# A change to a kernel

A Trainium2 kernel in raw Bass. Each change is traced through the code before it is run; then its result is given, and at the end why.

## The inputs

From the reference program:

~~~python
D_MODEL = 1024
BATCH = 1
SEQ = 512
DEPTH = 2
N_MIXERS = 2
RMS_EPS = 1e-6
LN_EPS = 1e-5
CHUNK = 128
A_WIDTH = 2 * D_MODEL
A_GROUPS = 8
A_GROUP_DIM = A_WIDTH // A_GROUPS
B_WIDTH = 3 * D_MODEL // 2
B_HEADS = 12
B_HEAD_DIM = B_WIDTH // B_HEADS
CONV_WIDTH = 4
RG_C = 8.0
N_A_LAYERS = (DEPTH + 1) // 2
N_B_LAYERS = DEPTH // 2
DEPTH_2 = 1
N_MEM = 256
EPS = 1e-6
FOX_HEADS = 8
FOX_HEAD_DIM = 64
FOX_WIDTH = FOX_HEADS * FOX_HEAD_DIM
Q_BLOCK = 128
GDN_HEADS = 4
GDN_HEAD_DIM = 128
GDN_WIDTH = GDN_HEADS * GDN_HEAD_DIM
CHUNK_2 = 64
MIX_WIDTH = FOX_WIDTH + GDN_WIDTH
IN_PROJ_SIZES = (FOX_WIDTH, FOX_WIDTH, FOX_WIDTH, FOX_HEADS,
                 GDN_WIDTH, GDN_WIDTH, GDN_WIDTH, GDN_WIDTH, GDN_HEADS, GDN_HEADS)
IN_PROJ_WIDTH = sum(IN_PROJ_SIZES)
SPLIT_POINTS = tuple(np.cumsum(IN_PROJ_SIZES)[:-1].tolist())
MEM_HEADS = 4
MEM_HEAD_DIM = D_MODEL // MEM_HEADS
D_FF = 2816
FFN_RESIDUAL_WEIGHT = 0.5
_drawn_inputs = setup_inputs
def setup_inputs(seed=0):
    out = dict(first_inputs(seed))
    for name, value in second_inputs(seed + 1).items():
        if name != "x":
            out[name + "_2"] = value
    return out
def setup_inputs(seed=0):
    import zlib
    import numpy as np
    out = dict(_drawn_inputs(seed))
    spreads = {}
    factors = {'a_ln_w': 3.056,
     'a_ln_b': 7.842,
     'b_gate_a_b': 8.0,
     'b_gate_x_b': 8.0,
     'ffn1_pre_norm_2': 3.209,
     'ffn1_post_norm_2': 4.552,
     'gdn_out_norm_2': 5.106,
     'mix_post_norm_2': 4.205,
     'mem_pre_norm_2': 4.91,
     'mem_kv_norm_2': 3.409,
     'mem_post_norm_2': 17.773,
     'ffn2_pre_norm_2': 87.209,
     'ffn2_post_norm_2': 158.943}
    for name, (base, spread) in spreads.items():
        noise = np.random.default_rng([zlib.crc32(name.encode()), seed]).standard_normal(out[name].shape)
        drawn = base * np.exp(spread * noise) if base else spread * noise
        out[name] = __import__('jax').numpy.asarray(drawn.astype(out[name].dtype))
    for name, factor in factors.items():
        out[name] = (out[name] * factor).astype(out[name].dtype)
    return out
~~~

## The kernel

This version passes the check below. Parts that the changes do not touch are left out, as marked.

~~~python
from contextlib import ExitStack
import numpy as np
import concourse.bass as bass
from concourse import mybir
F32 = mybir.dt.float32
F32R = mybir.dt.float32r
I32 = mybir.dt.int32
ALU = mybir.AluOpType
ACT = mybir.ActivationFunctionType
AX = mybir.AxisListType
P = 128
SEQ = 512
TOK = SEQ // P
D = 1024
KD = D // P
# ... lines 16 to 22 left out
FOXH, FOXD = 8, 64
GH, GD = 4, 128
# ... lines 25 to 29 left out
RMS_EPS = 1e-6
# ... lines 31 to 33 left out
SLOT = (0, 6, 12, 17)
RMAX = 22
# ... lines 36 to 50 left out
        self.name, self.rounds, self.tiles = name, rounds, tiles
        self.units = UNITS[tiles]
        self.base = 0
    def used(self, r, j):
        return 4 * (self.base + r) + j + 1
# ... lines 56 to 63 left out
PH = {ph.name: ph for ph in PHASES}
def number(phases):
    base = 0
    for ph in phases:
        ph.base = base
        base += ph.rounds
        assert ph.rounds % 2 == 0
def rounds(eng, ph, body, step=None, last_apart=False):
    before = step.n if step else 0
    for parity in range(2):
# ... lines 74 to 126 left out
    def due(self, name, value):
        return self(name), value + self.start.get(name, 0)
class Chain:
    def __init__(self, eng, sem):
        self.eng, self.sem, self.at, self.n = eng, sem, 0, 0
    def __call__(self, instruction):
        instruction.then_inc(self.sem, 1)
        self.at = self.at + 1
        self.n += 1
        self.eng.wait_ge(self.sem, self.at)
def first(r):
    return isinstance(r, int) and r == 0
def build(nc, dram, out, phases=PHASES, dump=None):
# ... lines 140 to 142 left out
    with ctx:
# ... lines 144 to 147 left out
        XH = place("x_hi", 16, [KD, SEQ], F32R)
        XL = place("x_lo", 32, [KD, SEQ], F32R)
        F = place("branch_out", 32, [KD, SEQ])
        YAT = 48
        RAW = place("raw_weights", 144, [2, RMAX, P])
        WH = place("weights_hi", 166, [RMAX, P], F32R)
        WL = place("weights_lo", 177, [RMAX, P], F32R)
        T = place("temps", 188, [7, SEQ])
        RB = place("rms_rows", 202, [SEQ])
        IDENT = place("ident", 204, [P])
        ONES = place("ones", 204.5, [P])
        V_ = place("vecs", 205, [NVEC])
        SM = place("small_cols", 206.5, [64])
        SC = place("scratch_cols", 206.75, [128])
# ... lines 162 to 164 left out
        PS = [ctx.enter_context(nc.psum_tensor(f"bank{i}", [P, SEQ], F32))[:, :] for i in range(8)]
        S = Sems(nc, ctx)
        due = S.due
        units_ready, units_used = S("units_ready"), S("units_used")
# ... lines 169 to 202 left out
        def split_unit(pool, ph, r, j, parity):
            n, at = ph.units[j], sum(ph.units[:j])
            hi, lo = WH[:, SLOT[j]:SLOT[j] + n, :], WL[:, SLOT[j]:SLOT[j] + n, :]
            raw = RAW[:, parity, at:at + n, :]
            if not (isinstance(r, int) and ph.base + r == 0):
                wait(pool, units_used, 4 * (ph.base - 1) + j + 1 + 4 * r)
            nc.gpsimd.tensor_scalar(hi, raw, 1.0, 0.0, ALU.mult, ALU.add).then_inc(S("units_hi"), 1)
            pool.wait_ge(*due("units_hi", 4 * ph.base + j + 1 + 4 * r))
            nc.gpsimd.tensor_tensor(lo, raw, hi.bitcast(F32), ALU.subtract).then_inc(units_ready, 1)
        def loaded(pool, ph, parity, pair):
            pool.wait_ge(*due(f"raw{parity}", pair * 16 + (8 * ph.base + 16 * parity)))
        def pool_split(pool):
            for ph in phases:
# ... lines 216 to 224 left out
                elif ph.name == "mix_out":
                    pool_fox_lo(pool)
                    pool_levels(pool)
# ... lines 228 to 233 stand in the diff
                        loaded(pool, ph, parity, pair)
                    for j in range(4):
                        if very_first:
                            pool.wait_ge(*due(f"raw_first{j}", 16))
                        split_unit(pool, ph, r, j, parity)
# ... lines 239 to 244 stand in the diff
                pe.wait_ge(units_ready, ph.used(r, j))
                for t in range(ph.units[j]):
                    if ready:
                        ready(k)
                    wh, wl = WH[:, SLOT[j] + t, :], WL[:, SLOT[j] + t, :]
# ... lines 250 to 254 left out
        def tile_pair(pe, ph, banks, xh, xl, ready):
            for k in range(KD):
                ready(k)
                for i in range(2):
# ... lines 259 to 261 left out
                    wh, wl = WH[:, SLOT[j] + t, :], WL[:, SLOT[j] + t, :]
# ... lines 263 to 268 left out
        def token_tiles(pe, ph, r, parity, banks, xh, xl, ready=None, free=None):
            for j in range(4):
# ... lines 271 to 275 left out
                wl = WL[:, SLOT[j]:SLOT[j] + 4, :].rearrange("p t n -> p (t n)")
# ... lines 277 to 287 left out
        def pe_sum(pe, name, acc, ps, count=KD, ntok=TOK):
# ... lines 289 to 292 left out
        def pe_spread(pe, name, diag, ps, n=SEQ):
            pe.wait_ge(*due(f"{name}_diag", 1))
            nc.tensor.matmul(ps[:, 0:n], ONES[:, :], diag, start=True, stop=True).then_inc(S(f"{name}_rows"), 1)
        def inverse_root(step, out_, x, scratch):
            y, z, w = scratch
            step(nc.vector.tensor_scalar(y.bitcast(I32), x.bitcast(I32), -0.5, float(0x5F3759DF), ALU.mult, ALU.add))
            step(nc.vector.tensor_scalar(w, x, -0.5, None, ALU.mult))
            for i in range(3):
                step(nc.vector.tensor_tensor(z, y, w, ALU.mult))
                step(nc.vector.tensor_tensor(z, z, y, ALU.mult))
                step(nc.vector.scalar_tensor_tensor(out=out_ if i == 2 else y, in0=z, scalar=1.5, in1=y, op0=ALU.add, op1=ALU.mult))
        def scratch(n):
            return [PS[7][:, 128:128 + n], SC[:, 0:n], SC[:, 32:32 + n]]
        def bank_cols(n, i=0):
            return PS[7][:, 224 + 32 * i:224 + 32 * i + n]
        def dve_column(dve, step, name, ps, width, eps, n=TOK, col=None):
            dve.wait_ge(*due(f"{name}_sum", 1))
# ... lines 310 to 314 left out
        def dve_diag(dve, step, name, diag, n=TOK, at=0):
# ... lines 316 to 320 left out
        def act_split(act, name, k, parity, src, gain, ready, sq_scales=(None,)):
# ... lines 322 to 344 left out
        def act_rows(act, name, ps, dst, n=SEQ):
# ... lines 346 to 407 left out
            def body(r, parity, pair):
                if parity:
                    for i in range(TOK):
                        dve.wait_ge(*due("a_v_free", pair * 4 + (i + 1)))
                        step(nc.vector.bn_stats(BN[:, i, pair, :], A_V[:, i, bass.ds(pair * SEQ, SEQ)]))
# ... lines 413 to 441 left out
            def body(r, parity, pair):
                wait(act, *due("a_tu", r + 1))
                nc.scalar.activation(T[:, 3, :], T[:, 0, :], ACT.Gelu_apprx_tanh).then_inc(S("a_gu"), 1)
                wait(act, *due("a_tg", r + 1))
                nc.scalar.activation(T[:, 4, :], T[:, 1, :], ACT.Tanh, scale=0.5).then_inc(S("a_th"), 1)
                wait(act, *due("a_y", r + 1))
                nc.scalar.activation(A_YH[:, r, :], T[:, 5, :], ACT.Copy).then_inc(S("a_yh"), 1)
# ... lines 449 to 480 left out
            def body(r, parity, pair):
                bank_free(pe, "a_x", r)
                feature_tile(pe, PO, r, range(4), PS[parity], A_YH, A_YL,
                             (lambda k: pe.wait_ge(*due("a_yl", k + 1))) if first(r) else None)
# ... lines 485 to 492 left out
            def body(r, parity, pair):
                dve.wait_ge(units_used, PO.used(r, 3))
                nc.vector.tensor_tensor(X[:, r, :], PS[parity], X[:, r, :], ALU.add).then_inc(S("a_x"), 1)
                dve_split(dve, "s1", r, parity, X[:, r, :], vec("norm1", r), [(PS[5], ACC)])
# ... lines 497 to 652 left out
                nc.vector.scalar_tensor_tensor(out=Y_, in0=THG, scalar=1.0, in1=B_TG[:, parity, :], op0=ALU.add, op1=ALU.mult).then_inc(S("b_sg"), 1)
# ... lines 654 to 715 left out
            def body(r, parity, pair):
                dve.wait_ge(units_used, PBO.used(r, 3))
                nc.vector.tensor_tensor(X[:, r, :], PS[parity], X[:, r, :], ALU.add).then_inc(S("b_x"), 1)
                dve.wait_ge(*due("b_x", r + 1))
                dve_split(dve, "s2", r, parity, X[:, r, :], NG[:, bass.ds(r, 1)], [(PS[4], ACC), (PS[5], ACC2)])
# ... lines 721 to 737 left out
            def body(r, parity, pair):
                wait(act, *due(f"{f}_tg", r + 1))
                nc.scalar.activation(T[:, 2, :], T[:, 0, :], ACT.Silu).then_inc(S(f"{f}_sg"), 1)
                wait(act, *due(f"{f}_y", r + 1))
                nc.scalar.activation(Y_H[:, r, :], T[:, 3, :], ACT.Copy).then_inc(S(f"{f}_yh"), 1)
# ... lines 743 to 756 left out
        def act_branch_tile(act, n, k, parity, src, to=F):
            nc.scalar.activation(to[:, k, :], src, ACT.Copy).then_inc(S(f"{n}_f"), 1)
            if not (isinstance(k, int) and k < 2):
                wait(act, *due(f"{n}_added", k - 1))
            nc.scalar.activation(T[:, parity, :], src, ACT.Square).then_inc(S(f"{n}_sq"), 1)
# ... lines 762 to 771 left out
        def pe_ffn_down(pe, f, n, after=None):
            ph = PH[f"{f}_down"]
            def body(r, parity, pair):
                if first(r):
                    pe.wait_ge(*due(f"{f}_tu", PH[f"{f}_up"].rounds))
                bank_free(pe, f"{n}_sq", r)
                feature_tile(pe, ph, r, range(4), PS[parity], Y_H, Y_L,
                             (lambda k: pe.wait_ge(*due(f"{f}_yl", k + 1))) if first(r) else None)
                if after and isinstance(r, int):
                    after(r)
            rounds(pe, ph, body)
        def act_ffn_down(act, f, n, after=None):
            ph = PH[f"{f}_down"]
            def body(r, parity, pair):
                wait(act, units_used, ph.used(r, 3))
                act_branch_tile(act, n, r, parity, PS[parity])
                if after and isinstance(r, int):
                    after(r)
            rounds(act, ph, body)
        def dve_ffn_down(dve, step, f, n, after=None):
            def body(r, parity, pair):
                dve_branch_tile(dve, n, r, parity)
                if after and isinstance(r, int) and r < 2:
                    after(r)
# ... lines 796 to 798 left out
        def dve_residual(dve, step, n, k, gain, weight, f, pooled=False):
# ... lines 800 to 821 left out
        def dve_join(dve, step, n, gain, weight, nxt, next_gain, bank, f=F, pooled=False):
# ... lines 823 to 829 left out
        def act_join(act, n, nxt, next_gain, before=None, pooled=False):
# ... lines 831 to 935 left out
        PFV, PFQ, PSM, PGQ, PGZ, PMO = (PH[n] for n in ("fox_v", "fox_qk", "small", "gdn_qkv", "gdn_z", "mix_out"))
# ... lines 937 to 939 left out
        GQKV = place("gdn_qkv_t", YAT + 24, [12, SEQ])
        GZ = place("gdn_z_t", YAT + 48, [GH, SEQ])
        R_ = place("token_rows", YAT + 56, [SEQ])
        COLS = place("token_cols", YAT + 58, [TOK, P])
        ZAT = YAT + 64.0625
        G_XB = [place("gdn_xb_a", YAT + 60, [SEQ + 8]), place("gdn_xb_b", ZAT + 28.5, [SEQ + 8])]
# ... lines 946 to 948 left out
        MASKS = place("masks", ZAT + 24, [8, P])
        CM, INC = MASKS[:, 0, :], MASKS[:, 1, :]
        LEVELS = (1, 2, 4, 8, 16, 32)
        F_ROWS, B_ROWS, G_ROWS, E_ROWS = 0, 32, 64, 96
# ... lines 953 to 957 left out
        def pool_mask(pool, i):
            n = [4 * i]
            def done(instruction):
                n[0] += 1
                instruction.then_inc(S("masks"), 1)
                pool.wait_ge(*due("masks", n[0]))
            def keep(m, op, pattern, base, cm, fill=0.0):
                done(nc.gpsimd.affine_select(out=m, in_=m, compare_op=op, fill=fill, base=base, pattern=pattern, channel_multiplier=cm))
            if i < len(LEVELS):
# ... lines 967 to 969 left out
                keep(v, ALU.is_ge, [[-2 * b, P // (2 * b)], [0, 2 * b]], 0, 1)
# ... lines 971 to 978 stand in the diff
                if first(r):
                    pe.wait_ge(*due("f1_sq", KD))
                    pe.wait_ge(*due("mk", KD))
                token_tiles(pe, PFV, r, parity, PS[2:6], XH, XL, lambda k: pe.wait_ge(*due("s3_lo", k + 1)))
# ... lines 983 to 987 left out
            for r in range(2):
                for j in range(4):
                    k = 4 * r + j
                    pe.wait_ge(units_ready, PSM.used(r, j))
                    wh, wl = WH[:, SLOT[j], :], WL[:, SLOT[j], :]
# ... lines 993 to 1004 left out
        NCONV, NTILES = 3 * GH, 4 * GH
# ... lines 1006 to 1025 stand in the diff
            last.then_inc(units_used, 1)
        def dve_mix_read(dve, t):
            ph, r, i = mix_tile(t)
            dve.wait_ge(units_used, ph.used(r, 2 * i + 1))
# ... lines 1030 to 1040 stand in the diff
            for tap in range(3):
                conv = nc.vector.scalar_tensor_tensor(out=acc, in0=G_XB[t % 2][:, 5 + tap:5 + tap + SEQ], scalar=vec("gconv", NCONV * tap + t), in1=acc, op0=ALU.mult, op1=ALU.add)
# ... lines 1043 to 1046 left out
        def dve_mix_gate(dve, t):
            to, x, name = (GQKV[:, t, :], T[:, 2 + t % 2, :], "g_qkv") if t < NCONV else (GZ[:, t - NCONV, :], T[:, 4 + t % 2, :], "g_zs")
            dve.wait_ge(*due("g_th", t + 1))
            nc.vector.scalar_tensor_tensor(out=to, in0=to, scalar=1.0, in1=x, op0=ALU.add, op1=ALU.mult).then_inc(S(name), 1)
# ... lines 1051 to 1055 left out
        def act_mix_end(act, t):
            if t < NCONV:
                act.wait_ge(*due("g_conv", t + 1))
                nc.scalar.activation(GQKV[:, t, :], T[:, 2 + t % 2, :], ACT.Tanh, scale=0.5).then_inc(S("g_th"), 1)
            else:
                act.wait_ge(*due("g_z", t - NCONV + 1))
                nc.scalar.activation(GZ[:, t - NCONV, :], T[:, 4 + t % 2, :], ACT.Tanh, scale=0.5).then_inc(S("g_th"), 1)
# ... lines 1063 to 1135 left out
        STEPS = FOXH * TOK
        def row_of(pe, at, n, i, ps):
            sel = IDENT[at:at + n, at + i:at + i + 1].to_broadcast([n, P])
# ... lines 1139 to 1145 stand in the diff
                        if h >= 1:
                            pe.wait_ge(*due("fx_rowc", h))
                        row_of(pe, F_ROWS, 8, h, PS[7]).then_inc(S("fx_row"), 1)
# ... lines 1149 to 1153 left out
                if 0 <= j < STEPS:
# ... lines 1155 to 1158 left out
                        last = nc.tensor.transpose(PS[2 + j % 2][:, kt * P:(kt + 1) * P], FP[:, j % 2, kt * P:(kt + 1) * P], IDENT[:, :])
# ... lines 1160 to 1167 stand in the diff
                pe.wait_ge(*due("fx_oc", h // 2))
            half = slice(64 * (h % 2), 64 * (h % 2) + 64)
# ... lines 1170 to 1173 left out
        def dve_fox(dve, step):
# ... lines 1175 to 1177 left out
            for i in range(STEPS + 1):
# ... lines 1179 to 1182 left out
                if i < STEPS:
# ... lines 1184 to 1187 left out
                    if i >= 2:
                        dve.wait_ge(*due("fx_e", i - 1))
                    nc.vector.scalar_tensor_tensor(out=s[:, 0:n], in0=PS[i % 2][:, 0:n], scalar=COLS[:, qt, F_ROWS + h:F_ROWS + h + 1], in1=T[:, h % 2, 0:n], op0=ALU.add, op1=ALU.subtract).then_inc(S("fx_sv"), 1)
                    dve.wait_ge(*due("fx_sv", i + 1))
                    step(nc.vector.tensor_tensor(s[:, n - P:n], s[:, n - P:n], CM, ALU.add))
# ... lines 1193 to 1205 stand in the diff
                ph, r = (PGQ, r) if r < PGQ.rounds else (PGZ, r - PGQ.rounds)
                if j == 0:
                    loaded(pool, ph, r % 2, r // 2)
                split_unit(pool, ph, r, j, r % 2)
            for u in range(4):
                unit(u)
            for i in range(STEPS):
# ... lines 1213 to 1222 stand in the diff
                nc.gpsimd.tensor_tensor(XL[:, m, :], FQ[:, m, :], XH[:, m, :].bitcast(F32), ALU.subtract).then_inc(S("fx_lo"), 1)
        def act_fox(act):
            MXC, SUMC = SC[:, 0:32], SC[:, 32:64]
            for i in range(STEPS + 3):
                h, qt = divmod(i, TOK)
                if i < STEPS:
# ... lines 1229 to 1237 left out
                    nc.scalar.activation(FP[:, i % 2, 0:n], FS[:, i % 2, 0:n], ACT.Exp, bias=MXC[:, i:i + 1], accum_out=SUMC[:, i:i + 1]).then_inc(S("fx_e"), 1)
# ... lines 1239 to 1246 stand in the diff
                    act.wait_ge(*due("fx_t", j + 1))
                    if jh >= 2 and jq == 0:
                        act.wait_ge(*due("fx_o", jh - 1))
                    nc.scalar.activation(FPT[:, jh % 2, 0:jq + 1, jq * P:(jq + 1) * P], PS[2 + j % 2][:, 0:(jq + 1) * P].rearrange("p (k q) -> p k q", q=P), ACT.Copy).then_inc(S("fx_pt"), 1)
# ... lines 1251 to 1269 left out
        GR = place("gdn_g_rows", ZAT, [GH, SEQ])
        GC = place("gdn_level", ZAT, [TOK, SEQ])
        GO = place("gdn_o_t", ZAT, [GH, SEQ])
        EG = place("gdn_exp_g", ZAT + 8, [GH, SEQ])
        GKB = place("gdn_k_beta", ZAT + 16, [GH, SEQ])
# ... lines 1275 to 1277 left out
        NC = SM[:, 32:64]
        CE = COLS[:, :, 104:124].rearrange("p t (a h) -> p t a h", h=GH)
        heads = lambda ap: ap.rearrange("p (h c) -> p h c", h=GH)
# ... lines 1281 to 1303 stand in the diff
            nc.vector.tensor_tensor(
# ... lines 1305 to 1332 stand in the diff
                    pe.wait_ge(*due("g_lt1", p - 1))
# ... lines 1334 to 1339 stand in the diff
                    last = nc.tensor.matmul(PS[2 + p % 2][:, h * P:(h + 1) * P], GQKV[:, 4 + h, tile_of(p)], GQKV[:, h, tile_of(p)], start=True, stop=True)
# ... lines 1341 to 1347 left out
        def dve_turned_k(dve, p):
            dve.wait_ge(*due("g_ktt", p + 1))
# ... lines 1350 to 1410 stand in the diff
                for p in range(TOK):
                    if n == 0:
                        pool.wait_ge(*due("g_lt1", p + 1))
                        if p == 0:
                            pool.wait_ge(*due("g_dec", TOK))
                    else:
                        pool.wait_ge(*due("g_u", (n - 1) * TOK + p + 1))
# ... lines 1418 to 1423 stand in the diff
                        nc.gpsimd.tensor_tensor(GQKV[:, h, :], GQKV[:, h, :], EG[:, h, :], ALU.mult).then_inc(S("g_qe"), 1)
# ... lines 1425 to 1511 left out
        def pe_chunks(pe):
# ... lines 1513 to 1529 left out
            for p in range(TOK):
# ... lines 1531 to 1553 left out
                    last = nc.tensor.matmul(PS[2 + p % 2][:, hh], new[:, hh], GAT[:, p, hh], start=p == 0 and h == 0, stop=h == GH - 1)
# ... lines 1555 to 1562 stand in the diff
                last = nc.tensor.matmul(PS[7][:, 4 * h + p:4 * h + p + 1], T[:, p % 2, tile_of(h)], ONES[:, 0:1], start=True, stop=True)
            last.then_inc(S("go_sums"), 1)
# ... lines 1565 to 1570 stand in the diff
                act.wait_ge(*due("g_w", p + 1))
                nc.scalar.activation(GWN[:, p, :], PS[p % 2], ACT.Copy, scale=-1.0).then_inc(S("g_wn"), 1)
                act.wait_ge(*due("g_uraw", p + 1))
                nc.scalar.activation(GU_[:, p, :], PS[2 + p % 2], ACT.Copy).then_inc(S("g_uu"), 1)
            for p in range(TOK):
                act.wait_ge(*due("c_o", p + 1))
                nc.scalar.activation(GO[:, :, tile_of(p)], heads(PS[2 + p % 2]), ACT.Copy).then_inc(S("c_oc"), 1)
# ... lines 1578 to 1616 left out
                nc.vector.tensor_tensor(XL[:, 4 + h, :], T[:, 4 + h % 2, :], XH[:, 4 + h, :].bitcast(F32), ALU.subtract).then_inc(S("mx_lo"), 1)
        PMV, PMQ, PMEMO = (PH[n] for n in ("mem_v", "mem_q", "mem_o"))
        F2 = place("branch_out_2", YAT, [KD, SEQ])
# ... lines 1620 to 1626 left out
        def pe_branch(pe, ph, n, ready=None):
            def body(r, parity, pair):
                for i in range(2):
                    if not (isinstance(r, int) and r < 2):
                        pe.wait_ge(*due(f"{n}_sq", r * 2 + (i - 3)))
                    feature_tile(pe, ph, r, (2 * i, 2 * i + 1), PS[2 * parity + i], XH, XL, ready if first(r) and i == 0 else None)
            rounds(pe, ph, body)
        def act_branch(act, ph, n, to):
            def body(r, parity, pair):
                for i in range(2):
                    wait(act, units_used, ph.used(r, 2 * i + 1))
                    if not (isinstance(r, int) and r == 0):
                        wait(act, *due(f"{n}_added", r * 2 + (i - 1)))
                    nc.scalar.activation(to[:, r * 2 + i, :], PS[2 * parity + i], ACT.Copy).then_inc(S(f"{n}_f"), 1)
                    nc.scalar.activation(T[:, i, :], PS[2 * parity + i], ACT.Square).then_inc(S(f"{n}_sq"), 1)
            rounds(act, ph, body)
        def dve_branch(dve, ph, n):
# ... lines 1644 to 1660 left out
        def dve_mem_prepare(dve):
            dve.wait_ge(*due("mem_in", 32))
            for k in range(KD):
                dve.wait_ge(*due("m2_hi", k + 1))
                nc.vector.scalar_tensor_tensor(out=MXL[:, k, :], in0=MRAW[:, k, :], scalar=vec("mem_kv", k), in1=MXH[:, k, :].bitcast(F32), op0=ALU.mult, op1=ALU.subtract).then_inc(S("m2_lo"), 1)
        def pe_mem_kv(pe):
            def values(r, parity, pair):
                if first(r):
                    pe.wait_ge(*due("m2_lo", KD))
                def free(i):
                    if not (isinstance(r, int) and r < 2):
                        pe.wait_ge(*due("mv", pair * 2 + (i - 1)))
                token_tiles(pe, PMV, r, parity, PS[4:6], MXH, MXL, None, free)
                if first(r):
# ... lines 1675 to 1803 left out
        def _(pe):
# ... lines 1805 to 1814 left out
            if reached("mix_out"):
# ... lines 1816 to 1818 left out
# ... lines 1819 to 1825 stand in the diff
                pe_branch(pe, PMEMO, "mo", lambda k: pe.wait_ge(*due("ma_lo", k + 1)))
# ... lines 1827 to 1839 left out
        def _(act):
# ... lines 1841 to 1855 left out
            if reached("mix_out"):
# ... lines 1857 to 1859 left out
# ... lines 1860 to 1866 stand in the diff
                act_branch(act, PMEMO, "mo", F2)
                act_rows(act, "mo", PS[6], RB[:, :])
# ... lines 1869 to 1875 left out
        def _(dve):
# ... lines 1877 to 1891 left out
            if reached("mix_out"):
# ... lines 1893 to 1895 left out
# ... lines 1896 to 1902 stand in the diff
                dve_branch(dve, PMEMO, "mo")
# ... lines 1904 to 1917 left out
def _cols(w, m):
    k = w.shape[0] // P
# ... lines 1920 to 1925 stand in the diff
# ... lines 1926 to 1929 left out
def layout(i):
# ... lines 1931 to 1947 left out
    FOX, GDN = FOXH * FOXD, GH * GD
    at = np.cumsum([0, FOX, FOX, FOX, FOXH, GDN, GDN, GDN, GDN, GH, GH])
    part = [w[:, at[n]:at[n + 1]] for n in range(10)]
# ... lines 1951 to 1954 left out
    a["small"] = _cols(small, 0).reshape(P, 2, 4 * P).transpose(1, 0, 2)
# ... lines 1956 to 1962 stand in the diff
    a["mem_q"], a["mem_o"] = _tiles(i["mem_w_q_2"][0], pairs), _tiles(i["mem_w_o_2"][0], pairs)
# ... lines 1964 to 1990 left out
~~~

## The check

Each version is built for the chip and then run in the instruction-level simulator with its race detector on. The run must end, and the outputs must be finite and agree with the reference within bounds. A version can fail by a data race, a semaphore race, a deadlock, NaN or inf, wrong values, a read of memory that it has not written, or a refusal by the build. The simulator fills memory that was never written with NaN and refuses most reads of bytes that still belong to an earlier tile.

## Change 1, to the kernel above

~~~diff
--- before.py
+++ after.py
@@ -228,6 +228,9 @@
                     pool_gates(pool)
                 elif ph.name == "ffn2_up":
                     after_first = lambda: pool_residuals(pool, "mo", "mem_post", 1.0, F2)
+                if ph.name == "mix_out":
+                    pool_mix_out(pool)
+                    continue
                 def body(r, parity, pair, ph=ph, after_first=after_first):
                     very_first = isinstance(r, int) and ph.base + r == 0
                     if not very_first:
@@ -239,6 +242,14 @@
                     if first(r) and after_first:
                         after_first()
                 rounds(pool, ph, body)
+        def pool_mix_out(pool):
+            def body(r, parity, pair):
+                if first(r):
+                    return
+                loaded(pool, PMO, parity, pair)
+                for j in range(4):
+                    split_unit(pool, PMO, r, j, parity)
+            rounds(pool, PMO, body)
         def feature_tile(pe, ph, r, js, ps, xh, xl, ready=None):
             k, last_k = 0, sum(ph.units[j] for j in js) - 1
             for j in js:
@@ -971,8 +982,8 @@
                 keep(v, ALU.is_ge, [[2 * b, P // (2 * b)], [0, 2 * b]], b - 1, -1)
                 keep(v, ALU.is_ge, [[0, P // (2 * b)], [1, 2 * b]], -b, 0)
                 return
-            done(nc.gpsimd.memset(INC, 1.0))
-            keep(INC, ALU.is_ge, [[1, P]], 0, -1)
+            done(nc.gpsimd.memset(INC, 0.0))
+            keep(INC, ALU.is_ge, [[1, P]], 0, -1, fill=-1e30)
         N_MASKS = 4 * len(LEVELS) + 2
         def pe_mix_in(pe):
             def fox_v(r, parity, pair):
@@ -1006,20 +1017,23 @@
         def mix_tile(t):
             r, i = divmod(t, 2)
             return (PGQ, r, i) if t < NCONV else (PGZ, r - NCONV // 2, i)
+        def mix_bank(t):
+            return PS[5 + t % 2] if t < NCONV else PS[5 if t % 2 == 0 else 0]
         def pe_mix_half(pe, t, half):
             ph, r, i = mix_tile(t)
             if half == 0 and t == 0:
                 pe.wait_ge(*due("cols", 1))
-            if half == 0 and t >= 2:
-                if t - 1 <= NCONV:
-                    pe.wait_ge(*due("g_xb", t - 1))
-                else:
-                    pe.wait_ge(*due("g_z", t - 1 - NCONV))
+            if half == 0 and 2 <= t <= NCONV:
+                pe.wait_ge(*due("g_xb", t - 1))
+            elif half == 0 and t == NCONV + 1:
+                pe.wait_ge(*due("fx_sv", STEPS))
+            elif half == 0 and t > NCONV:
+                pe.wait_ge(*due("g_z", t - 1 - NCONV))
             j = 2 * i + half
             pe.wait_ge(units_ready, ph.used(r, j))
             for q in range(4):
                 k = 4 * half + q
-                wh, wl, ps = WH[:, SLOT[j] + q, :], WL[:, SLOT[j] + q, :], PS[5 + t % 2]
+                wh, wl, ps = WH[:, SLOT[j] + q, :], WL[:, SLOT[j] + q, :], mix_bank(t)
                 nc.tensor.matmul(ps, wh, XH[:, k, :], start=k == 0, stop=False)
                 nc.tensor.matmul(ps, wl, XH[:, k, :], start=False, stop=False)
                 last = nc.tensor.matmul(ps, wh, XL[:, k, :], start=False, stop=k == KD - 1)
@@ -1030,11 +1044,11 @@
             if t < NCONV:
                 if t >= 2:
                     dve.wait_ge(*due("g_conv", t - 1))
-                nc.vector.tensor_tensor(G_XB[t % 2][:, 8:8 + SEQ], PS[5 + t % 2], RB[:, :], ALU.mult).then_inc(S("g_xb"), 1)
+                nc.vector.tensor_tensor(G_XB[t % 2][:, 8:8 + SEQ], mix_bank(t), RB[:, :], ALU.mult).then_inc(S("g_xb"), 1)
             else:
                 if t >= NCONV + 2:
                     dve.wait_ge(*due("g_zs", t - NCONV - 1))
-                nc.vector.tensor_tensor(T[:, 4 + t % 2, :], PS[5 + t % 2], RB[:, :], ALU.mult).then_inc(S("g_z"), 1)
+                nc.vector.tensor_tensor(T[:, 4 + t % 2, :], mix_bank(t), RB[:, :], ALU.mult).then_inc(S("g_z"), 1)
         def dve_mix_taps(dve, t):
             dve.wait_ge(*due("g_c0", t + 1))
             acc = T[:, 2 + t % 2, :]
@@ -1139,7 +1153,7 @@
             return nc.tensor.matmul(ps, sel, R_[at:at + n, :], start=True, stop=True)
         def pe_fox(pe):
             pe.wait_ge(*due("fk", PFQ.rounds))
-            for i in range(STEPS + 5):
+            for i in range(STEPS + 2):
                 h, qt = divmod(i, TOK)
                 if i < STEPS:
                     if qt == 0:
@@ -1160,8 +1174,14 @@
                     last.then_inc(S("fx_t"), 1)
                 if i >= 8 and qt == 0:
                     fox_out(pe, h - 2)
-                if i < 2 * NTILES:
+                if i < 2 * NCONV:
                     pe_mix_half(pe, *divmod(i, 2))
+                elif i > 2 * NCONV:
+                    if i <= STEPS:
+                        pe_square_sums(pe, i - 2 * NCONV - 1)
+                    if i >= STEPS:
+                        pe_mix_half(pe, NCONV, i - STEPS)
+            fox_out(pe, FOXH - 1)
         def fox_out(pe, h):
             pe.wait_ge(*due("fx_pt", TOK * (h + 1)))
             if h >= 2 and h % 2 == 0:
@@ -1193,13 +1213,12 @@
                     step(nc.vector.reduce_max(MXC[:, i:i + 1], s[:, 0:n], axis=AX.X))
                     nc.vector.tensor_scalar(MXC[:, i:i + 1], MXC[:, i:i + 1], -1.0, None, ALU.mult).then_inc(S("fx_nm"), 1)
                 t = i // 2
-                if i % 2 == 0 and 0 <= t - 2 < NTILES:
+                if i % 2 == 0 and 0 <= t - 2 < NCONV:
                     dve_mix_gate(dve, t - 2)
-                if i % 2 and t < NTILES:
+                if i % 2 and t < NCONV:
                     dve_mix_read(dve, t)
                 elif i % 2 == 0 and 1 <= t <= NCONV:
                     dve_mix_taps(dve, t - 1)
-            dve_mix_gate(dve, NTILES - 1)
         def pool_fox(pool):
             def unit(u):
                 r, j = divmod(u, 4)
@@ -1213,10 +1232,12 @@
                 n = (i % TOK + 1) * P
                 pool.wait_ge(*due("fx_r", i + 1))
                 nc.gpsimd.tensor_scalar(FP[:, i % 2, 0:n], FP[:, i % 2, 0:n], SC[:, 32 + i:33 + i], None, ALU.mult).then_inc(S("fx_p"), 1)
-                if i + 4 < 2 * NTILES:
+                if i < 2 * NCONV:
                     unit(i + 4)
                 if i % 4 == 3 and i // 4 <= len(LEVELS):
                     pool_mask(pool, i // 4)
+            for u in range(2 * NCONV + 4, 2 * NTILES):
+                unit(u)
         def pool_fox_lo(pool):
             for m in range(FOXH // 2):
                 pool.wait_ge(*due("fx_hi", m + 1))
@@ -1239,8 +1260,10 @@
                 t = i // 2 - 1
                 if i % 2 == 0 and 0 <= t < NCONV:
                     act_mix_start(act, t)
-                elif i % 2 and 0 <= t < NTILES:
+                elif i % 2 and 0 <= t < NCONV:
                     act_mix_end(act, t)
+                if 2 * NCONV <= i < STEPS:
+                    act_square(act, i - 2 * NCONV)
                 j = i - 3
                 if 0 <= j < STEPS:
                     jh, jq = divmod(j, TOK)
@@ -1281,23 +1304,25 @@
         across = lambda col: col.unsqueeze(2).to_broadcast([P, GH, P])
         every = lambda mask: mask.unsqueeze(1).to_broadcast([P, GH, P])
         tile_of = lambda p: slice(p * P, (p + 1) * P)
-        def pe_norms(pe, name, src_ready, count, n_cols):
-            for j in range(count):
-                pe.wait_ge(*due(src_ready, j + 1))
-                for i in range(TOK):
-                    last = nc.tensor.matmul(PS[7][:, 4 * j + i:4 * j + i + 1], T[:, j % 2, tile_of(i)], ONES[:, 0:1], start=True, stop=True)
-                last.then_inc(S(f"{name}_sums"), 1)
-        def pe_spreads(pe, name, count):
-            for j in range(count):
-                pe.wait_ge(*due(f"{name}_diags", j + 1))
-                if j >= 2:
-                    pe.wait_ge(*due(f"{name}_scaled", j - 1))
-                nc.tensor.matmul(PS[4 + j % 2], ONES[:, :], T[:, 2 + j % 2, :], start=True, stop=True).then_inc(S(f"{name}_spread"), 1)
-        def act_squares(act, name, tiles):
-            for j, tile in enumerate(tiles):
-                if j >= 2:
-                    act.wait_ge(*due(f"{name}_sums", j - 1))
-                nc.scalar.activation(T[:, j % 2, :], tile, ACT.Square).then_inc(S(f"{name}_sq"), 1)
+        NORMED = 2 * GH
+        def act_square(act, j):
+            act.wait_ge(*due("g_qkv", j + 1))
+            if j >= 2:
+                act.wait_ge(*due("gl_sums", j - 1))
+            nc.scalar.activation(T[:, 4 + j % 2, :], GQKV[:, j, :], ACT.Square).then_inc(S("gl_sq"), 1)
+        def pe_square_sums(pe, j):
+            pe.wait_ge(*due("gl_sq", j + 1))
+            if j == 0:
+                pe.wait_ge(*due("g_xb", NCONV))
+            for i in range(TOK):
+                last = nc.tensor.matmul(PS[6][:, 4 * j + i:4 * j + i + 1], T[:, 4 + j % 2, tile_of(i)], ONES[:, 0:1], start=True, stop=True)
+            last.then_inc(S("gl_sums"), 1)
+        SPREAD_BANKS = {"gl": (2, 6), "go": (4, 5)}
+        def pe_spread_tile(pe, name, j):
+            pe.wait_ge(*due(f"{name}_diags", j + 1))
+            if j >= 2:
+                pe.wait_ge(*due(f"{name}_scaled", j - 1))
+            nc.tensor.matmul(PS[SPREAD_BANKS[name][j % 2]], ONES[:, :], T[:, 2 + j % 2, :], start=True, stop=True).then_inc(S(f"{name}_spread"), 1)
         def dve_diags(dve, name, cols, j):
             if j >= 2:
                 dve.wait_ge(*due(f"{name}_spread", j - 1))
@@ -1305,28 +1330,52 @@
                 heads(T[:, 2 + j % 2, :]), every(IDENT[:, :]),
                 cols[:, 4 * j:4 * j + 4].unsqueeze(2).to_broadcast([P, TOK, P]), ALU.mult).then_inc(S(f"{name}_diags"), 1)
         def pe_gdn_products(pe):
-            pe.wait_ge(*due("fx_e", STEPS))
-            pe_norms(pe, "gl", "gl_sq", 8, 32)
-            for h in range(GH):
+            def g_row(h):
                 if h >= 2:
                     pe.wait_ge(*due("g_er", h - 1))
-                elif h == 0:
+                row_of(pe, G_ROWS, GH, h, PS[1 + 2 * (h % 2)]).then_inc(S("g_row"), 1)
+            def b_row(h):
+                if h < 2:
+                    pe.wait_ge(*due("g_er", h + 3))
+                else:
+                    pe.wait_ge(*due("g_kb", h - 1))
+                row_of(pe, B_ROWS, GH, h, PS[1 + 2 * (h % 2)]).then_inc(S("g_brow"), 1)
+            z = lambda n, half: pe_mix_half(pe, NCONV + n, half)
+            spread = lambda j: pe_spread_tile(pe, "gl", j)
+            pe.wait_ge(*due("fx_sv", STEPS))
+            g_row(0)
+            g_row(1)
+            z(1, 0)
+            g_row(2)
+            g_row(3)
+            spread(0)
+            spread(1)
+            z(1, 1)
+            spread(2)
+            spread(3)
+            z(2, 0)
+            spread(4)
+            spread(5)
+            z(2, 1)
+            spread(6)
+            spread(7)
+            z(3, 0)
+            b_row(0)
+            b_row(1)
+            z(3, 1)
+            b_row(2)
+            b_row(3)
+            for p in range(TOK):
+                if p == 0:
                     pe.wait_ge(*due("fx_oc", FOXH // 2))
-                row_of(pe, G_ROWS, GH, h, PS[h % 2]).then_inc(S("g_row"), 1)
-            pe_spreads(pe, "gl", 8)
-            for h in range(GH):
-                if h >= 2:
-                    pe.wait_ge(*due("g_kb", h - 1))
-                row_of(pe, B_ROWS, GH, h, PS[2 + h % 2]).then_inc(S("g_brow"), 1)
-            for p in range(TOK):
-                if p < 2:
-                    pe.wait_ge(*due("gl_scaled", 8))
+                elif p == 1:
+                    pe.wait_ge(*due("g_z", 3))
                 else:
                     pe.wait_ge(*due("g_vb", p - 1))
                 for h in range(GH):
                     last = nc.tensor.transpose(PS[4 + p % 2][:, h * P:(h + 1) * P], GQKV[:, 8 + h, tile_of(p)], IDENT[:, :])
                 last.then_inc(S("g_vt"), 1)
-            pe.wait_ge(*due("g_er", GH))
+            pe.wait_ge(*due("g_z", GH))
             pe.wait_ge(*due("g_kb", GH))
             for p in range(TOK):
                 if p >= 2:
@@ -1334,6 +1383,8 @@
                 for h in range(GH):
                     last = nc.tensor.matmul(PS[p % 2][:, h * P:(h + 1) * P], GQKV[:, 4 + h, tile_of(p)], GKB[:, h, tile_of(p)], start=True, stop=True)
                 last.then_inc(S("g_kk"), 1)
+                if p == 0:
+                    pe.wait_ge(*due("gl_scaled", NORMED))
                 if p >= 2:
                     pe.wait_ge(*due("g_at", p - 1))
                 for h in range(GH):
@@ -1350,61 +1401,87 @@
             nc.vector.tensor_tensor(heads(GKE[:, p, :]), heads(PS[6 + p % 2]), across(CE[:, p, 1, :]), ALU.mult).then_inc(S("g_ke"), 1)
             nc.vector.tensor_tensor(heads(GKT[:, p, :]), heads(PS[6 + p % 2]), across(CE[:, p, 2, :]), ALU.mult).then_inc(S("g_kt"), 1)
         def act_gdn_products(act):
-            act.wait_ge(*due("g_qkv", NCONV))
-            act_squares(act, "gl", [GQKV[:, j, :] for j in range(8)])
+            def decay(p):
+                act.wait_ge(*due("g_dec", p + 1))
+                if p >= 2:
+                    act.wait_ge(*due("g_lt1", p - 1))
+                    act.wait_ge(*due("g_at", p - 1))
+                for h in range(GH):
+                    last = nc.scalar.activation(T[:, DEXP[p % 2], tile_of(h)], T[:, DEC[p % 2], tile_of(h)], ACT.Exp, bias=NGC[:, p * GH + h:p * GH + h + 1])
+                last.then_inc(S("g_dexp"), 1)
             nc.scalar.activation(CE[:, :, 0, :], COLS[:, :, G_ROWS:G_ROWS + GH], ACT.Exp).then_inc(S("g_ce"), 1)
             nc.scalar.activation(CE[:, :, 2, :], COLS[:, :, E_ROWS:E_ROWS + GH], ACT.Exp).then_inc(S("g_ce"), 1)
             for h in range(GH):
                 act.wait_ge(*due("g_row", h + 1))
-                nc.scalar.activation(GR[:, h, :], PS[h % 2], ACT.Copy).then_inc(S("g_gr"), 1)
-                nc.scalar.activation(EG[:, h, :], PS[h % 2], ACT.Exp).then_inc(S("g_er"), 1)
+                nc.scalar.activation(GR[:, h, :], PS[1 + 2 * (h % 2)], ACT.Copy).then_inc(S("g_gr"), 1)
+                nc.scalar.activation(EG[:, h, :], PS[1 + 2 * (h % 2)], ACT.Exp).then_inc(S("g_er"), 1)
+            for n in range(3):
+                act_mix_end(act, NCONV + n)
+            decay(0)
+            act_mix_end(act, NCONV + 3)
             act_fox_hi(act)
-            for p in range(TOK):
-                act.wait_ge(*due("g_dec", p + 1))
-                if p >= 2:
-                    act.wait_ge(*due("g_lt1", p - 1))
-                    act.wait_ge(*due("g_at", p - 1))
-                nc.scalar.activation(T[:, DEXP[p % 2], :], T[:, DEC[p % 2], :], ACT.Exp).then_inc(S("g_dexp"), 1)
-        DEC, DEXP = (0, 4), (1, 5)
+            for p in range(1, TOK):
+                decay(p)
+        DEC, DEXP = (0, 3), (1, 2)
+        NGC = SC[:, 64:64 + TOK * GH]
         def dve_gdn_products(dve, step):
-            def decay_exponent(p):
-                for h in range(GH):
-                    last = nc.vector.tensor_scalar(T[:, DEC[p % 2], h * P:(h + 1) * P], GR[:, h, tile_of(p)], COLS[:, p, G_ROWS + h:G_ROWS + h + 1], 0.0, ALU.subtract, ALU.min)
-                last.then_inc(S("g_dec"), 1)
+            def masked_rows(p):
+                if p == 0:
+                    dve.wait_ge(*due("g_gr", GH))
+                elif p == 1:
+                    dve.wait_ge(*due("gl_spread", NORMED))
+                nc.vector.tensor_tensor(heads(T[:, DEC[p % 2], :]), GR[:, :, tile_of(p)], every(INC), ALU.add).then_inc(S("g_dec"), 1)
+            def beta_keys(h):
+                dve.wait_ge(*due("g_brow", h + 1))
+                nc.vector.tensor_tensor(GKB[:, h, :], GQKV[:, 4 + h, :], PS[1 + 2 * (h % 2)], ALU.mult).then_inc(S("g_kb"), 1)
+            z_read = lambda n: dve_mix_read(dve, NCONV + n)
+            z_gate = lambda n: dve_mix_gate(dve, NCONV + n)
             x = PS[7][:, 96:128]
-            dve.wait_ge(*due("gl_sums", 8))
-            step(nc.vector.tensor_scalar(x, PS[7][:, 0:32], 4 * RMS_EPS, None, ALU.add))
+            dve.wait_ge(*due("gl_sums", NORMED))
+            step(nc.vector.tensor_scalar(x, PS[6][:, 0:32], 4 * RMS_EPS, None, ALU.add))
             inverse_root(step, NC, x, scratch(32))
             step(nc.vector.tensor_scalar(NC[:, 0:16], NC[:, 0:16], GD ** -0.5, None, ALU.mult))
             dve_diags(dve, "gl", NC, 0)
-            for j in range(8):
-                if j < 7:
+            z_read(0)
+            step(nc.vector.tensor_scalar(NGC.rearrange("p (t h) -> p t h", h=GH), COLS[:, :, G_ROWS:G_ROWS + GH], -1.0, None, ALU.mult))
+            for j in range(NORMED):
+                if j < NORMED - 1:
                     dve_diags(dve, "gl", NC, j + 1)
                 dve.wait_ge(*due("gl_spread", j + 1))
-                nc.vector.tensor_tensor(GQKV[:, j, :], GQKV[:, j, :], PS[4 + j % 2], ALU.mult).then_inc(S("gl_scaled"), 1)
-            dve.wait_ge(*due("gl_scaled", 8))
+                nc.vector.tensor_tensor(GQKV[:, j, :], GQKV[:, j, :], PS[SPREAD_BANKS["gl"][j % 2]], ALU.mult).then_inc(S("gl_scaled"), 1)
+                if j == 1:
+                    z_gate(0)
+                elif j == 2:
+                    z_read(1)
+                elif j == 4:
+                    z_gate(1)
+                elif j == 6:
+                    z_read(2)
+            dve.wait_ge(*due("gl_scaled", NORMED))
             dve.wait_ge(*due("g_ce", 2))
             step(nc.vector.tensor_tensor(CE[:, :, 1, :], CE[:, :, 0, :], COLS[:, :, B_ROWS:B_ROWS + GH], ALU.mult))
-            dve.wait_ge(*due("g_er", GH))
-            decay_exponent(0)
-            for h in range(GH):
-                dve.wait_ge(*due("g_brow", h + 1))
-                nc.vector.tensor_tensor(GKB[:, h, :], GQKV[:, 4 + h, :], PS[2 + h % 2], ALU.mult).then_inc(S("g_kb"), 1)
-            decay_exponent(1)
+            dve.wait_ge(*due("masks", N_MASKS))
+            masked_rows(0)
+            z_gate(2)
+            beta_keys(0)
+            beta_keys(1)
+            z_read(3)
+            masked_rows(1)
+            beta_keys(2)
+            beta_keys(3)
+            z_gate(3)
             for p in range(TOK):
                 dve.wait_ge(*due("g_vt", p + 1))
                 nc.vector.scalar_tensor_tensor(out=heads(GVB[:, p, :]), in0=heads(PS[4 + p % 2]), scalar=0.5, in1=across(COLS[:, p, B_ROWS:B_ROWS + GH]), op0=ALU.mult, op1=ALU.mult).then_inc(S("g_vb"), 1)
-            dve.wait_ge(*due("masks", N_MASKS))
             for p in range(TOK):
                 decay = T[:, DEXP[p % 2], :]
                 dve.wait_ge(*due("g_dexp", p + 1))
-                step(nc.vector.tensor_tensor(heads(decay), heads(decay), every(INC), ALU.mult))
                 dve.wait_ge(*due("g_kk", p + 1))
                 nc.vector.tensor_tensor(GLT[:, p, :], PS[p % 2], decay, ALU.mult).then_inc(S("g_lt1"), 1)
                 dve.wait_ge(*due("g_qk", p + 1))
                 nc.vector.tensor_tensor(GAT[:, p, :], PS[2 + p % 2], decay, ALU.mult).then_inc(S("g_at"), 1)
                 if p + 2 < TOK:
-                    decay_exponent(p + 2)
+                    masked_rows(p + 2)
             dve.wait_ge(*due("fx_lo", FOXH // 2))
         def pool_levels(pool):
             for n, b in enumerate(LEVELS):
@@ -1418,6 +1495,10 @@
                         if n == 1:
                             pool.wait_ge(*due("g_s", p + 1))
                     nc.gpsimd.tensor_tensor(heads(GC[:, p, :]), heads(GLT[:, p, :]), every(MASKS[:, 2 + n, :]), ALU.mult).then_inc(S("g_c"), 1)
+                if n >= 2:
+                    if n == 2:
+                        loaded(pool, PMO, 0, 0)
+                    split_unit(pool, PMO, 0, n - 2, 0)
                 if n == 1:
                     for h in range(GH):
                         pool.wait_ge(*due("g_qk", TOK))
@@ -1555,8 +1636,50 @@
                 last.then_inc(S("c_o"), 1)
                 if p:
                     pe_go_sums(pe, p - 1)
+            pe.wait_ge(*due("fx_lo", FOXH // 2))
+            pe_mix_out_unit(pe, 0, 0)
             pe_go_sums(pe, TOK - 1)
-            pe_spreads(pe, "go", GH)
+            pe_mix_out_unit(pe, 0, 1)
+            pe_spread_tile(pe, "go", 0)
+            pe_spread_tile(pe, "go", 1)
+            pe.wait_ge(*due("c_oc", TOK - 1))
+            pe_mix_out_unit(pe, 0, 2)
+            pe_spread_tile(pe, "go", 2)
+            pe_spread_tile(pe, "go", 3)
+            pe.wait_ge(*due("c_oc", TOK))
+            pe_mix_out_unit(pe, 0, 3)
+        def out_bank(t):
+            return PS[t if t < 6 else t - 6]
+        def pe_mix_out_unit(pe, r, j):
+            t, part = 4 * (r // 2) + j, r % 2
+            pe.wait_ge(units_ready, PMO.used(r, j))
+            for q in range(4):
+                k = 4 * part + q
+                if r == 1 and j == 0:
+                    pe.wait_ge(*due("mx_lo", q + 1))
+                wh, wl, ps = WH[:, SLOT[j] + q, :], WL[:, SLOT[j] + q, :], out_bank(t)
+                nc.tensor.matmul(ps, wh, XH[:, k, :], start=k == 0, stop=False)
+                nc.tensor.matmul(ps, wl, XH[:, k, :], start=False, stop=False)
+                last = nc.tensor.matmul(ps, wh, XL[:, k, :], start=False, stop=k == KD - 1)
+            last.then_inc(units_used, 1)
+        def pe_mix_out(pe):
+            for j in range(4):
+                pe_mix_out_unit(pe, 1, j)
+            for j in range(4):
+                if j < 2:
+                    pe.wait_ge(*due("go_scaled", GH))
+                else:
+                    pe.wait_ge(*due("mx_sq", j - 1))
+                pe_mix_out_unit(pe, 2, j)
+            for j in range(4):
+                pe_mix_out_unit(pe, 3, j)
+        def act_mix_out(act):
+            for t in range(KD):
+                act.wait_ge(units_used, PMO.used(1 + 2 * (t // 4), t % 4))
+                act_branch_tile(act, "mx", t, t % 2, out_bank(t), F2)
+        def dve_mix_out(dve):
+            for t in range(KD):
+                dve_branch_tile(dve, "mx", t, t % 2)
         def pe_go_sums(pe, p):
             pe.wait_ge(*due("go_sq", p + 1))
             for h in range(GH):
@@ -1565,6 +1688,8 @@
         def pool_gates(pool):
             for p in range(TOK):
                 pool.wait_ge(*due("go_sq", p + 1))
+                if p == 0:
+                    pool.wait_ge(*due("g_zs", GH))
                 nc.gpsimd.tensor_tensor(GO[:, :, tile_of(p)], GO[:, :, tile_of(p)], GZ[:, :, tile_of(p)], ALU.mult).then_inc(S("go_gated"), 1)
         def act_chunks(act):
             for p in range(TOK):
@@ -1819,7 +1944,7 @@
                 pe_gdn_products(pe)
                 pe_levels(pe)
                 pe_chunks(pe)
-                pe_branch(pe, PMO, "mx", lambda k: pe.wait_ge(*due("mx_lo", max(k - 3, 1))))
+                pe_mix_out(pe)
             if reached("mem_o"):
                 pe_mem_kv(pe)
                 pe_mem_attention(pe)
@@ -1860,7 +1985,7 @@
                 act_levels(act)
                 act_chunks(act)
                 act_mem_prepare(act)
-                act_branch(act, PMO, "mx", F2)
+                act_mix_out(act)
             if reached("mem_o"):
                 act_mem_kv(act)
                 act_mem_attention(act)
@@ -1896,7 +2021,7 @@
                 dve_levels(dve, step)
                 dve_chunks(dve, step)
                 dve_mem_prepare(dve)
-                dve_branch(dve, PMO, "mx")
+                dve_mix_out(dve)
             if reached("mem_o"):
                 dve_mem_kv(dve, step)
                 dve_mem_attention(dve, step)
@@ -1920,6 +2045,8 @@
     return w[:, m * P:(m + 1) * P].reshape(k, P, P).transpose(1, 0, 2)
 def _tiles(w, order):
     return np.stack([np.concatenate([_cols(w, a), _cols(w, b)], 1).reshape(P, -1) for a, b in order])
+def _halves(w):
+    return np.stack([np.concatenate([_cols(w, m)[:, 4 * part:4 * part + 4] for m in range(at, at + 4)], 1).reshape(P, -1) for at in (0, 4) for part in (0, 1)])
 def _singles(w):
     return np.stack([_cols(w, m).reshape(P, -1) for m in range(w.shape[1] // P)])
 def _moving(w):
@@ -1956,7 +2083,7 @@
     qkv = np.concatenate(part[4:7], 1)
     a["gdn_qkv"] = _tiles(qkv, [(m, m + 1) for m in range(0, 12, 2)])
     a["gdn_z"] = _tiles(part[7], [(0, 1), (2, 3)])
-    a["mix_out"] = _tiles(i["w_out_2"][0], [(m, m + 1) for m in range(0, 8, 2)])
+    a["mix_out"] = _halves(i["w_out_2"][0])
     pairs = [(m, m + 1) for m in range(0, 8, 2)]
     kv = i["mem_w_kv_2"][0]
     a["mem_k"], a["mem_v"] = _tiles(kv[:, :D], pairs), _moving(kv[:, D:])
~~~

### Trace

1. Hunks in order.
 - Pool: `pool_mix_out`; round 0 leaves the ordinary loop.
 - `INC` becomes additive, 0 or -1e30.
 - `mix_bank`: z tiles 12..15 use banks 5,0,5,0.
 - `pe_fox` shrinks to STEPS+2 trips, takes in the `gl` square sums (bank 6, T4/T5) and z tile 12. The DVE, Pool and ACT fox loops are cut to NCONV.
 - GDN products: rows in banks 1/3, spreads in 2/6, z halves interleaved, `DEC=(0,3)`, `DEXP=(1,2)`, `NGC` in SC 64:80.
 - `pool_levels` splits mix_out units 0..3.
 - The end of `pe_chunks` runs round 0 of mix_out; `out_bank`, `_halves` and the `g_zs` wait are new.

2. Mask. `keep(INC, is_ge, [[1,P]], 0, -1, fill=-1e30)` keeps 0 for column >= partition and puts -1e30 elsewhere. `masked_rows` adds it to GR, and ACT takes Exp with bias `-g_p`. Kept entries give exp(g_j - g_p); the others give exp(-1e30) = 0. The DVE multiplication by `INC` is gone, which matches. Masks end at Pool i=27, count 26, and DVE waits `masks` N_MASKS before `masked_rows(0)`.

3. z units. Pool makes units 0..3, then i+4 for i<24 (up to 27), then 28..31. Unit 28 waits for unit 24, which PE consumes at i=32. PE order is 12h0, 12h1 (i=32,33), 13h0, 13h1, 14, 15, so `units_used` rises in unit order. Unit 31 waits for `z(1,1)`, which needs only unit 27. No cycle appears.

4. z banks. t=12 in bank 5 waits `g_xb` 11 (tile 10). t=13 in bank 0 waits `fx_sv` 32. t=14 waits `g_z` 1 and t=15 waits `g_z` 2. `g_row` 0/1 write banks 1/3: bank 1 is freed by `fx_sv` 32, bank 3 by the `fx_pt` 32 wait in `fox_out(7)`. `b_row(0)` waits `g_er` 3 and `b_row(1)` waits 4. Spreads: bank 6 is read by DVE into x before `gl_diags`. `g_vt` p=1 waits `g_z` 3, and `g_kk` waits `g_z` 4 and `g_kb` 4. No collision is found.

5. Could DVE, ACT and PE wait in a ring? DVE j=2 does `z_read(1)` after scaled 3; PE issued `z(1,1)` before `spread(2)`. j=6 reads tile 14, whose `z(2,1)` stands before `spread(6)`. `z_read(3)` follows `beta_keys(1)`, and PE puts `z(3,1)` before `b_row(2)`, which waits `g_kb` 1. ACT `decay(0)` needs `g_dec` 1, before `z_read(3)`; `act_mix_end(15)` comes next. It closes.

6. Does `act_fox_hi` overwrite XH under z matmuls? It stands behind `act_mix_end(NCONV+3)`, which waits `g_z` 4, after the last z half. Pool's XL writes wait `fx_hi`. Closed.

7. T slots. Squares use T4/T5; square j waits `gl_sums` j-1. `z_read(0)` writes T4 after `gl_sums` 8. T2/T3 diagonals precede `masked_rows(1)`, which waits `gl_spread` 8 before writing T3; ACT's T2 write waits `g_dec` 2. `masked_rows(2)` rewrites T0 after `g_dexp` 1. Clean.

8. Fox progress. ACT square 7 at i=31 waits `gl_sums` 6, emitted at PE i=30, which waits `gl_sq` 6 from ACT i=29. `fox_out(7)` waits `fx_pt` 32, ACT i=34 with j=31, which needs transpose 31. The PE offset of j is in a left-out line; an offset of at most 2 lets the shortened loop reach 31.

9. The removed wait. `pe_gdn_products` used to begin with `fx_e` STEPS and all norms stood after the whole of `pe_fox`, so `gl_sums` 8 followed every transpose and thereby every Pool scaling. Now sums 7 are at PE i=32. DVE does `dve.wait_ge(gl_sums, NORMED)`, a step into x, then `inverse_root(step, NC, x, scratch(32))`. `scratch` gives y=PS[7], z=SC[:,0:32], w=SC[:,32:64]; the second instruction inside writes w.

10. Who else uses those columns? MXC = SC[:,0:32], SUMC = SC[:,32:64]. Pool at i=31 waits `fx_r` 32 and reads `SC[:, 63:64]` as the scalar for `FP`, incrementing `fx_p` to 32. Is that read ordered before DVE's write of w?
 - DVE produces `fx_r` 32 itself, which orders Pool after DVE, not before.
 - `gl_sums` 8 needs `gl_sq` 8, from ACT i=31, which does not depend on Pool i=31.
 - PE at i=32 does `fox_out(6)`, waiting `fx_pt` 28: no help.
 - Its transposes at i=32, with j = i-2 = 30, can only need `fx_p` 31. Transpose 31 and `fx_p` 32 belong to i=33, after sums 7.
 So nothing in the printed lines orders Pool's read of column 63 before DVE's write of SC[:,32:64]. The MXC half is safe: `fx_r` 32 follows `fx_e` 32, ACT's last read. An offset of 1 would close this; ACT's j = i-3 and the STEPS+2 trips fit 2 better.

11. GR over the fox buffers at ZAT: ACT writes after `g_row`, and the Trainium skill's TensorE page says matmuls complete in program order, so `fox_out` reads are over. Fine if those buffers lie there.

12. mix_out. `_halves` gives rounds (tiles 0-3, K 0-3), (0-3, K 4-7), (4-7, ...); PE uses t=4*(r//2)+j and k=4*part+q: equal. Pool splits round 0 at n=2..5, and `pool_mix_out` skips `first(r)`. Units 2/3 wait `c_oc` 3/4 for banks 2/3; tiles 4/5 wait `go_scaled` 4; tiles 6/7 (banks 0/1) wait `mx_sq` 1/2. Bank 0/1 use in `pe_chunks` is left out. `mx_lo` q+1 guards k=4+q. `pool_gates` waits `g_zs` 4.

13. Weighing: counts, banks and layout hold. The exposed place is SC[:,32:64], rewritten by DVE after `gl_sums` 8 while Pool's last fox scaling still owes its read of SC[:,63]. The wait chain that covered it moved with the sums from after the fox loop to trip 32. The forecast is an unordered Pool read against a DVE write, with the left-out PE offset as the remaining doubt.

Verdict before the run: it fails with a data race (chance of passing: 36 in 100).

### Result

The version failed with a data race.

~~~text
RaceCondition: Single-core race (core 0)
WRITE(scratch_cols_62) without proper synchronization with prior op READ(scratch_cols_62) which is Pool instruction #876, but this WRITE is only synchronized with Pool instructions through #875.
Prior Instruction I-1963 :  PL TensorScalarPtr wait:S[b_sg]>=44 out=[dt.float32@fox_p_98_set+512:[[1024, 128], [1, 512]]] in=[dt.float32@fox_p_98_set+512:[[1024, 128], [1, 512]], dt.float32@scratch_cols_62_set+63:[[128, 128], [1, 1]]] op0=AluOpType.mult reverse0=False op1=AluOpType.bypass reverse1=False apply_transpose=False is_tensor_scalar_addr=False is_scalar_tensor_tensor=False is_tensor_tensor_scan=False negate_second_output=False  update:S[fx_p]++1
Current Instruction I-11687 : DVE TensorScalarPtr wait:S[vector_steps]>=293 out=[dt.float32@scratch_cols_62_set+32:[[128, 128], [1, 32]]] in=[dt.float32@bank7_set+96:[[512, 128], [1, 32]], -0.5] op0=AluOpType.mult reverse0=False op1=AluOpType.bypass reverse1=False apply_transpose=False is_tensor_scalar_addr=False is_scalar_tensor_tensor=False is_tensor_tensor_scan=False negate_second_output=False  update:S[vector_steps]++1
~~~

## Trying a fix

Step 10 of the trace found this. Instruction #876, `PL TensorScalarPtr`, is the last fox scaling, reading `scratch_cols` column 63. The DVE instruction from `bank7` column 96 with -0.5 is `inverse_root`'s write of `w`, columns 32 to 63. DVE must wait for `fx_p` STEPS; `gl_sums` does not cover it.

~~~diff
--- before.py
+++ after.py
@@ -1439,4 +1439,5 @@
             x = PS[7][:, 96:128]
             dve.wait_ge(*due("gl_sums", NORMED))
+            dve.wait_ge(*due("fx_p", STEPS))
             step(nc.vector.tensor_scalar(x, PS[6][:, 0:32], 4 * RMS_EPS, None, ALU.add))
             inverse_root(step, NC, x, scratch(32))
~~~

The new wait puts Pool's read of column 63 before every scratch write in `inverse_root`. Pool's 32nd `fx_p` needs `fx_r` 32, which DVE likely issues inside `dve_fox`, and nothing that DVE does after the wait, so no ring appears. The early units and masks are also independent of it. The remaining risks are a left-out user of columns 64 to 79, semaphore reuse behind `fx_p`, and a later fault in the banks or the output rounds that this race hid. Chance of passing: 77 in 100.

The patched version failed with a data race.

~~~text
PsumBankConflict: PSUM bank conflict (core 0): PE WRITE(bank4) and the earlier Activation READ(bank4) both use PSUM bank 4, partitions 0-31, and nothing orders them: the earlier instruction is Activation instruction #571 and engine PE is only synchronized with Activation instructions through #565. Two engines may not access one 2048-byte PSUM bank within the same 32-partition quadrant at the same time, reads included and whether or not their bytes overlap (here partitions 0-127 on Activation and 0-127 on PE): the bank is one single-ported RAM per partition and the hardware does not arbitrate. On trn2 the NEFF runs to completion and NRT reports TRAINIUM_NC_ERROR_TYPE_PSUM_COLLISION (NRT_EXEC_COMPLETED_WITH_ERR, code 1004), a colliding read can return corrupted data and a colliding Activation or DVE write is mostly dropped; measured for every pairing of a PE write, an Activation read or write and a DVE read or write in one block, clean across quadrants and across banks. Order the two with a semaphore wait, or put them on different banks. (neuron-cc's scheduler fences such pairs, in a p
~~~

### A second try, on top of the first

The first race is gone; another that it hid shows. The message, cut at its end, sets a PE write of bank 4 against Activation read #571, with PE synchronized only through #565. `pe_mix_out`'s last Activation wait is `mx_sq` 2, the square of tile 1. `act_branch_tile` emits a copy and a square per tile, so the square of tile 4 comes six instructions later, which fits 571. The change's `out_bank` puts tiles 4 and 5 in banks 4 and 5; `act_branch` had kept them in banks 0 to 3. `pe_mem_kv` then writes `PS[4:6]`, and `free` waits for nothing at r below 2. PE must first wait until the squares are read. Waiting for `mx_sq` KD in `values` covers both banks, and banks 0 and 1 of tiles 6 and 7.

~~~diff
--- before.py
+++ after.py
@@ -1794,4 +1794,5 @@
                 if first(r):
                     pe.wait_ge(*due("m2_lo", KD))
+                    pe.wait_ge(*due("mx_sq", KD))
                 def free(i):
                     if not (isinstance(r, int) and r < 2):
~~~

Each square follows its tile's copy on Activation, so `mx_sq` 8 frees every output bank before the first memory value matmul. PE has issued all mix_out units by then, and the squares otherwise need only DVE's `mx_added`, which waits for no memory matmul, so no ring is seen. `fox_v` already uses the same form with `f1_sq`. The residual risk is a further conflict or wrong value in the memory phase, whose lines are mostly left out. Chance of passing: 77 in 100.

The patched version passed the check.

The run confirms both waits together; no run tested the second alone, and nothing was run on a chip. Both races are cured. `mx_sq` KD orders more than `PS[4:6]` needs: tiles 4 and 5 end at `mx_sq` 6. Whether a later write needs the reads of tiles 6 and 7 to be over is decided in left-out lines. The first wait also holds the step into `x`, which touches no `SC` column. That `fx_r` 32 comes inside `dve_fox` was guessed from left-out lines.

## Why change 1 failed

Both faults fall under one rule from the Trainium skill's overview: engines are independent, and unsynced access to the same memory is a real hazard. Before the change, `pe_norms` ran after all of `pe_fox`, hence after transpose 31 and the scaling it consumes. A chip could scale the last probability block by a wrong value; not run.

For PSUM the rule is stricter. The Trainium skill's PSUM page says that a TensorE write and a ScalarE read must not meet in one bank and quadrant, whichever bytes they touch, and that the hardware does not arbitrate. Matmuls of the next phase follow those of mix_out in PE's queue, but that queue orders nothing against ACT's later reads. Before the change `act_branch` read its tiles in banks 0 to 3 only, so the printed first writes of `pe_mem_kv` to banks 4 and 5 could not meet them.

The trace in hindsight. The forecast was right. Steps 9 and 10 decided it: the removed ordering, column 63, sums 7 at trip 32, `fx_pt` 28. The result bears out step 10: ordering through #875 fits offset 2.

Step 13 is false in "counts, banks and layout hold". Step 12 never followed banks 4 and 5 out of mix_out into `token_tiles(pe, PMV, r, parity, PS[4:6], ...)`. The first try made the same omission; its run showed the second race, and the patched version passes with both waits.

Steps 8, 10, 11 and 12 leaned partly on left-out lines.

To carry over. When a change moves a producer earlier in an engine's queue, list the scratch that its consumer overwrites and find, for each other engine's last read or write of those columns, the wait that orders it. When it gives a phase new PSUM banks, check the next phase's first accesses to them, reads and writes, too.
